# Layer-norm mean and mean-square reductions on the tensor engine moved from plain fp32 to split float32r operands

A Trainium2 kernel in Tile, reviewed for correctness before it was run.

## The reference

~~~python
import jax, jax.numpy as jnp
from jax import lax
import numpy as np
D_MODEL = 1024
BATCH = 1
SEQ = 256
DEPTH = 2
DEC_BATCH = 1
DEC_SEQ = 64
PAST_LEN = 256
CHUNK = 64
HEAD_DIM = 64
A_HEADS = D_MODEL // (2 * HEAD_DIM)
B_HEADS = D_MODEL // (2 * HEAD_DIM)
A_WIDTH = A_HEADS * HEAD_DIM
B_WIDTH = B_HEADS * HEAD_DIM
MIX_WIDTH = A_WIDTH + B_WIDTH
A_PAST_CHUNKS = 8
A_PAST = A_PAST_CHUNKS * CHUNK
A_BAND = A_PAST + CHUNK
REL_CLIP = 128
N_REL = 2 * REL_CLIP + 1
IDX_HEADS = 8
IDX_DIM = 64
TOPK_MAX = 256
Q_BLOCK = CHUNK
ROPE_THETA = 10000.0
D_FF = 4 * D_MODEL
LN_EPS = 1e-5
DN_ALPHA = (2 * DEPTH) ** 0.25
DN_BETA = (8 * DEPTH) ** -0.25
IN_SIZES = (A_WIDTH, A_WIDTH, A_WIDTH, B_WIDTH, B_WIDTH, B_WIDTH, IDX_HEADS * IDX_DIM, IDX_DIM, IDX_HEADS)
IN_WIDTH = 3 * A_WIDTH + 3 * B_WIDTH + IDX_HEADS * IDX_DIM + IDX_DIM + IDX_HEADS
kernel_name = 'hybrid_chunkband_dsa_streaming_encoder_step'
def layer_norm(x, g, b):
    xf = x.astype(jnp.float32)
    mu = jnp.mean(xf, -1, keepdims=True)
    var = jnp.mean(jnp.square(xf - mu), -1, keepdims=True)
    y = (xf - mu) * lax.rsqrt(var + LN_EPS)
    return (y * g.astype(jnp.float32) + b.astype(jnp.float32)).astype(x.dtype)
def rope(x, pos):
    half = x.shape[-1] // 2
    inv = ROPE_THETA ** (-jnp.arange(half, dtype=jnp.float32) / half)
    ang = pos.astype(jnp.float32)[:, None] * inv[None, :]
    shp = (pos.shape[0],) + (1,) * (x.ndim - 3) + (half,)
    cos = jnp.cos(ang).reshape(shp)
    sin = jnp.sin(ang).reshape(shp)
    xf = x.astype(jnp.float32)
    x1, x2 = xf[..., :half], xf[..., half:]
    return jnp.concatenate([x1 * cos - x2 * sin, x2 * cos + x1 * sin], -1).astype(x.dtype)
def project(x, w_in, pos):
    bsz, t = x.shape[0], x.shape[1]
    h = jnp.einsum('btd,de->bte', x, w_in)
    cuts = np.cumsum(IN_SIZES)[:-1].tolist()
    qa, ka, va, qb, kb, vb, qi, ki, wi = jnp.split(h, cuts, axis=-1)
    qa = qa.reshape(bsz, t, A_HEADS, HEAD_DIM)
    ka = ka.reshape(bsz, t, A_HEADS, HEAD_DIM)
    va = va.reshape(bsz, t, A_HEADS, HEAD_DIM)
    qb = rope(qb.reshape(bsz, t, B_HEADS, HEAD_DIM), pos)
    kb = rope(kb.reshape(bsz, t, B_HEADS, HEAD_DIM), pos)
    vb = vb.reshape(bsz, t, B_HEADS, HEAD_DIM)
    qi = rope(qi.reshape(bsz, t, IDX_HEADS, IDX_DIM), pos)
    ki = rope(ki, pos)
    wi = wi * (IDX_HEADS * IDX_DIM) ** -0.5
    return qa, ka, va, qb, kb, vb, qi, ki, wi
def band_bias(table, n_q, n_past):
    dist = jnp.arange(n_q)[:, None] + n_past - jnp.arange(n_past + n_q)[None, :]
    idx = jnp.clip(dist, -REL_CLIP, REL_CLIP) + REL_CLIP
    return table[:, idx].astype(jnp.float32)
def band_attention_prompt(q, k, v, table):
    bsz, s_len, nh, hd = q.shape
    nc = s_len // CHUNK
    pad = jnp.zeros((bsz, A_PAST, nh, hd), k.dtype)
    kp = jnp.concatenate([pad, k], 1)
    vp = jnp.concatenate([pad, v], 1)
    bias = band_bias(table, CHUNK, A_PAST)
    qc = q.reshape(bsz, nc, CHUNK, nh, hd).transpose(1, 0, 2, 3, 4)
    scale = hd ** -0.5
    def one_chunk(args):
        c, qblk = args
        start = c * CHUNK
        kb = lax.dynamic_slice_in_dim(kp, start, A_BAND, axis=1)
        vb = lax.dynamic_slice_in_dim(vp, start, A_BAND, axis=1)
        s = jnp.einsum('bqhd,bkhd->bhqk', qblk, kb, preferred_element_type=jnp.float32) * scale + bias
        kpos = start - A_PAST + jnp.arange(A_BAND)
        s = jnp.where(kpos[None, None, None, :] >= 0, s, -jnp.inf)
        p = jax.nn.softmax(s, axis=-1).astype(vb.dtype)
        return jnp.einsum('bhqk,bkhd->bqhd', p, vb)
    o = lax.map(one_chunk, (jnp.arange(nc), qc))
    return o.transpose(1, 0, 2, 3, 4).reshape(bsz, s_len, nh * hd)
def band_attention_step(q, k_new, v_new, k_cache, v_cache, table):
    bsz, t, nh, hd = q.shape
    p_len = k_cache.shape[1]
    kk = jnp.concatenate([k_cache, k_new], 1)
    vv = jnp.concatenate([v_cache, v_new], 1)
    bias = band_bias(table, t, p_len)
    s = jnp.einsum('bqhd,bkhd->bhqk', q, kk, preferred_element_type=jnp.float32) * hd ** -0.5 + bias
    p = jax.nn.softmax(s, axis=-1).astype(vv.dtype)
    return jnp.einsum('bhqk,bkhd->bqhd', p, vv).reshape(bsz, t, nh * hd)
def sparse_attend(q, k, v, qi, w, ki, q_pos, k_pos, topk):
    adm = (k_pos[None, :] // CHUNK) <= (q_pos[:, None] // CHUNK)
    dots = jnp.einsum('qhd,ld->qhl', qi, ki, preferred_element_type=jnp.float32)
    score = jnp.einsum('qh,qhl->ql', w.astype(jnp.float32), jax.nn.relu(dots))
    score = jnp.where(adm, score, -jnp.inf)
    _, idx = lax.top_k(score, topk)
    valid = jnp.take_along_axis(adm, idx, axis=1)
    kg = k[idx]
    vg = v[idx]
    s = jnp.einsum('qhd,qkhd->qhk', q, kg, preferred_element_type=jnp.float32) * q.shape[-1] ** -0.5
    s = jnp.where(valid[:, None, :], s, -jnp.inf)
    p = jax.nn.softmax(s, axis=-1).astype(vg.dtype)
    return jnp.einsum('qhk,qkhd->qhd', p, vg)
def sparse_attention_prompt(q, k, v, qi, w, ki, pos, topk):
    bsz, s_len, nh, hd = q.shape
    nb = s_len // Q_BLOCK
    pos_blk = pos.reshape(nb, Q_BLOCK)
    def per_seq(args):
        qs, ks, vs, qis, ws, kis = args
        def per_block(a):
            bq, bqi, bw, bpos = a
            return sparse_attend(bq, ks, vs, bqi, bw, kis, bpos, pos, topk)
        o = lax.map(per_block, (qs.reshape(nb, Q_BLOCK, nh, hd),
                                qis.reshape(nb, Q_BLOCK, IDX_HEADS, IDX_DIM),
                                ws.reshape(nb, Q_BLOCK, IDX_HEADS), pos_blk))
        return o.reshape(s_len, nh * hd)
    return lax.map(per_seq, (q, k, v, qi, w, ki))
def sparse_attention_step(q, k_new, v_new, qi, w, ki_new, k_cache, v_cache, ki_cache, topk):
    bsz, t, nh, hd = q.shape
    p_len = k_cache.shape[1]
    kk = jnp.concatenate([k_cache, k_new], 1)
    vv = jnp.concatenate([v_cache, v_new], 1)
    kki = jnp.concatenate([ki_cache, ki_new], 1)
    q_pos = p_len + jnp.arange(t)
    k_pos = jnp.arange(p_len + t)
    def per_seq(args):
        qs, ks, vs, qis, ws, kis = args
        return sparse_attend(qs, ks, vs, qis, ws, kis, q_pos, k_pos, topk)
    o = lax.map(per_seq, (q, kk, vv, qi, w, kki))
    return o.reshape(bsz, t, nh * hd)
def post_sublayers(x, oa, ob, w_out, ln1_g, ln1_b, w_up, w_down, ln2_g, ln2_b):
    mix = jnp.einsum('bte,ed->btd', jnp.concatenate([oa, ob], -1), w_out)
    x = layer_norm(DN_ALPHA * x + mix, ln1_g, ln1_b)
    hid = jnp.square(jax.nn.relu(jnp.einsum('btd,df->btf', x, w_up)))
    ff = jnp.einsum('btf,fd->btd', hid, w_down)
    return layer_norm(DN_ALPHA * x + ff, ln2_g, ln2_b)
def setup_inputs(seed: int = 0) -> dict:
    key = jax.random.key(seed)
    ks = jax.random.split(key, 20)
    f32 = jnp.float32
    a_keep = min(A_PAST, PAST_LEN)
    x_prompt = jax.random.normal(ks[0], (BATCH, SEQ, D_MODEL), f32)
    x_sample = jax.random.normal(ks[1], (DEC_BATCH, DEC_SEQ, D_MODEL), f32)
    cache_a_k = jax.random.normal(ks[2], (DEPTH, DEC_BATCH, a_keep, A_HEADS, HEAD_DIM), f32)
    cache_a_v = jax.random.normal(ks[3], (DEPTH, DEC_BATCH, a_keep, A_HEADS, HEAD_DIM), f32) * DN_BETA
    cache_b_k = jax.random.normal(ks[4], (DEPTH, DEC_BATCH, PAST_LEN, B_HEADS, HEAD_DIM), f32)
    cache_b_v = jax.random.normal(ks[5], (DEPTH, DEC_BATCH, PAST_LEN, B_HEADS, HEAD_DIM), f32) * DN_BETA
    cache_b_kidx = jax.random.normal(ks[6], (DEPTH, DEC_BATCH, PAST_LEN, IDX_DIM), f32)
    v_a0 = 2 * A_WIDTH
    v_b0 = 3 * A_WIDTH + 2 * B_WIDTH
    col_scale = jnp.ones((IN_WIDTH,), f32).at[v_a0:v_a0 + A_WIDTH].set(DN_BETA).at[v_b0:v_b0 + B_WIDTH].set(DN_BETA)
    w_in = jax.random.normal(ks[7], (DEPTH, D_MODEL, IN_WIDTH), f32) * D_MODEL ** -0.5 * col_scale
    rel_bias = jax.random.normal(ks[8], (DEPTH, A_HEADS, N_REL), f32) * 0.5
    w_out = jax.random.normal(ks[9], (DEPTH, MIX_WIDTH, D_MODEL), f32) * MIX_WIDTH ** -0.5 * DN_BETA
    ln1_g = 1.0 + 0.05 * jax.random.normal(ks[10], (DEPTH, D_MODEL), f32)
    ln1_b = 0.02 * jax.random.normal(ks[11], (DEPTH, D_MODEL), f32)
    w_up = jax.random.normal(ks[12], (DEPTH, D_MODEL, D_FF), f32) * D_MODEL ** -0.5 * DN_BETA
    w_down = jax.random.normal(ks[13], (DEPTH, D_FF, D_MODEL), f32) * D_FF ** -0.5 * DN_BETA
    ln2_g = 1.0 + 0.05 * jax.random.normal(ks[14], (DEPTH, D_MODEL), f32)
    ln2_b = 0.02 * jax.random.normal(ks[15], (DEPTH, D_MODEL), f32)
    return {'x_prompt': x_prompt, 'x_sample': x_sample,
            'cache_a_k': cache_a_k, 'cache_a_v': cache_a_v,
            'cache_b_k': cache_b_k, 'cache_b_v': cache_b_v, 'cache_b_kidx': cache_b_kidx,
            'w_in': w_in, 'rel_bias': rel_bias, 'w_out': w_out,
            'ln1_g': ln1_g, 'ln1_b': ln1_b, 'w_up': w_up, 'w_down': w_down,
            'ln2_g': ln2_g, 'ln2_b': ln2_b}
def reference(x_prompt, x_sample, cache_a_k, cache_a_v, cache_b_k, cache_b_v, cache_b_kidx,
              w_in, rel_bias, w_out, ln1_g, ln1_b, w_up, w_down, ln2_g, ln2_b):
    s_len = x_prompt.shape[1]
    t_len = x_sample.shape[1]
    p_len = cache_b_k.shape[2]
    pos_p = jnp.arange(s_len)
    pos_s = p_len + jnp.arange(t_len)
    topk_p = min(TOPK_MAX, s_len // 4)
    topk_s = min(TOPK_MAX, (p_len + t_len) // 4)
    keep_a = min(A_PAST, s_len)
    xp, xs = x_prompt, x_sample
    ak_p, av_p, bk_p, bv_p, bi_p = [], [], [], [], []
    ak_s, av_s, bk_s, bv_s, bi_s = [], [], [], [], []
    for l in range(DEPTH):
        qa, ka, va, qb, kb, vb, qi, ki, wi = project(xp, w_in[l], pos_p)
        oa = band_attention_prompt(qa, ka, va, rel_bias[l])
        ob = sparse_attention_prompt(qb, kb, vb, qi, wi, ki, pos_p, topk_p)
        xp = post_sublayers(xp, oa, ob, w_out[l], ln1_g[l], ln1_b[l], w_up[l], w_down[l], ln2_g[l], ln2_b[l])
        ak_p.append(ka[:, s_len - keep_a:])
        av_p.append(va[:, s_len - keep_a:])
        bk_p.append(kb)
        bv_p.append(vb)
        bi_p.append(ki)
        qa, ka, va, qb, kb, vb, qi, ki, wi = project(xs, w_in[l], pos_s)
        oa = band_attention_step(qa, ka, va, cache_a_k[l], cache_a_v[l], rel_bias[l])
        ob = sparse_attention_step(qb, kb, vb, qi, wi, ki, cache_b_k[l], cache_b_v[l], cache_b_kidx[l], topk_s)
        xs = post_sublayers(xs, oa, ob, w_out[l], ln1_g[l], ln1_b[l], w_up[l], w_down[l], ln2_g[l], ln2_b[l])
        ak_s.append(ka)
        av_s.append(va)
        bk_s.append(kb)
        bv_s.append(vb)
        bi_s.append(ki)
    return (xp, xs,
            jnp.stack(ak_p), jnp.stack(av_p), jnp.stack(bk_p), jnp.stack(bv_p), jnp.stack(bi_p),
            jnp.stack(ak_s), jnp.stack(av_s), jnp.stack(bk_s), jnp.stack(bv_s), jnp.stack(bi_s))
_drawn_inputs = setup_inputs
def setup_inputs(seed=0):
    import zlib
    import numpy as np
    out = dict(_drawn_inputs(seed))
    spreads = {}
    factors = {'cache_a_k': 4.623, 'cache_a_v': 3.633, 'rel_bias': 4.458}
    for name, (base, spread) in spreads.items():
        noise = np.random.default_rng([zlib.crc32(name.encode()), seed]).standard_normal(out[name].shape)
        drawn = base * np.exp(spread * noise) if base else spread * noise
        out[name] = __import__('jax').numpy.asarray(drawn.astype(out[name].dtype))
    for name, factor in factors.items():
        out[name] = (out[name] * factor).astype(out[name].dtype)
    return out
~~~

## The kernel before

This version passed the check below.

~~~python
from contextlib import ExitStack
from functools import partial
import numpy as np
import concourse.bass as bass
import concourse.tile as tile
from concourse import mybir
from concourse._compat import with_exitstack
from concourse.masks import make_identity
F32 = mybir.dt.float32
F32R = mybir.dt.float32r
AF = mybir.ActivationFunctionType
ALU = mybir.AluOpType
P = 128
DEPTH = 2
D = 1024
KD = D // P
TP = 256
TS = 64
T = TP + TS
TX = T + 2
HD = 64
NPAIR = 4
NKEY = 320
PAST = 256
DFF = 4096
NF = DFF // P
ALPHA = (2 * DEPTH) ** 0.25
EPS = 1e-5
WI_SCALE = float(np.float32((8 * 64) ** -0.5))
NEG = -1.0e30
TAKEN = -3.0e38
BARRED = -1.0e38
N_UNIT = 67
N_FIRST = 3
FIRST_W = 72 + 2 * P
N_DIST = 447
AHEAD = 4
N_DEFER = 7
N_OUTER = 2
N_SIDE = 4
N_WARM = 6
N_TAIL = 4
STORE = 10.0
TOKENS = slice(0, P), slice(P, 2 * P), slice(T - P, T)
WAIT = [{"lo": 3.4, "rope": 4.6, "scores": 3.4, "peaks": 0.0, "exps": 1.0, "normalise": 5.6, "turn": 3.0,
         "output": 2.0, "finish": 4.0, "value": 5.2, "keys": 6.0, "dots": 10.8, "clip": 0.0, "weigh": 0.2,
         "pick": 4.0, "a": 5.8, "measure": 6.6, "hidden": 4.4, "na": 3, "nb": 1, "pa": 0, "pb": 1, "turn_a": 8.2,
         "apply": 2.6, "renew": 6.2, "renew2": 1.2},
        {"lo": 3.4, "rope": 6.6, "scores": 5.6, "peaks": 0.0, "exps": 2.6, "normalise": 4.2, "turn": 25.8,
         "output": 3.8, "finish": 3.2, "value": 9.2, "keys": 3.0, "dots": 2.8, "clip": 0.0, "weigh": 2.8,
         "pick": 2.2, "a": 0.0, "measure": 3.2, "hidden": 4.0, "na": 2, "nb": 0, "pa": 0, "pb": 0, "turn_a": 5.0,
         "apply": 2.2, "renew": 8.6, "renew2": 1.2}]
IN_NAMES = ["ki0 qi0 qi3 qi2 qi1 qa0 qa1 va2 ka0 va1 ka1 va3 va0 ka3 qa3 ka2 qa2 qb0 kb0 qb3 kb3 qb1 kb1 kb2 qb2 "
            "vb2 vb3 vb1 vb0",
            "va1 va3 va2 va0 qa1 ka1 ka0 qa0 ki0 qi2 qi1 qi0 kb3 qi3 kb1 qa2 ka2 ka3 qa3 kb0 qb2 kb2 qb1 qb0 qb3 "
            "vb1 vb2 vb3 vb0"]
W_IN_ORDER = [[(n[:2], int(n[2])) for n in names.split()] for names in IN_NAMES]
W_IN_AT = {"qa": 0, "ka": 512, "va": 1024, "qb": 1536, "kb": 2048, "vb": 2560, "qi": 3072}
KI_AT = 3584
N_IN = len(W_IN_ORDER[0])
LAYER_UNITS = N_IN + 8 + 32 + 32
OUT_K_ORDER = list(range(8))
NEXT = 3 * 0.136
TURNED = np.concatenate([np.arange(h + 16 * b, h + 16 * b + 16) for b in range(2) for h in (0, HD // 2)])
PARTNER = [p ^ 16 for p in range(32)]
HALVES = [(h, slice(64 * h, 64 * h + 64)) for h in range(2)]
@with_exitstack
def encoder_step(ctx: ExitStack, tc: tile.TileContext, a: dict):
    nc = tc.nc
    ctx.enter_context(tc.manual_schedule())
    const = ctx.enter_context(tc.tile_pool(name="const", bufs=1))
    sb = ctx.enter_context(tc.tile_pool(name="sb", bufs=1))
    ps = ctx.enter_context(tc.tile_pool(name="ps", bufs=1, space=bass.MemoryType.PSUM))
    def ct(shape, name, dt=F32):
        return const.tile(shape, dt, name=name, tag=name)
    uid = [0]
    def st(shape, tag, bufs, dt=F32):
        uid[0] += 1
        return sb.tile(shape, dt, name=f"{tag}_{uid[0]}", tag=tag, bufs=bufs)
    def acc(tag, bufs):
        uid[0] += 1
        return ps.tile([P, 512], F32, name=f"{tag}_{uid[0]}", tag=tag, bufs=bufs)
    def main_acc():
        return acc("mm", 8 - N_SIDE)
    held = [0]
    def side_banks(n, fn, *args):
        if held[0] + n > N_SIDE:
            later(NEXT, fn, *args)
            return None
        held[0] += n
        return [acc("at", N_SIDE) for _ in range(n)]
    def release(n):
        held[0] -= n
    def unit(dt=F32, w=T):
        return st([P, 3 * P], "u", N_UNIT, dt)[:, :w]
    def temp(tag, bufs):
        return st([P, T], tag, bufs)
    clock = [0.0]
    agenda = []
    def later(dt, fn, *args):
        agenda.append((clock[0] + dt, len(agenda), fn, args))
    def advance(dt):
        clock[0] += dt
        while agenda:
            i = min(range(len(agenda)), key=lambda i: agenda[i][0])
            if agenda[i][0] > clock[0]:
                break
            _, _, fn, args = agenda.pop(i)
            fn(*args)
    def put(out, t):
        later(STORE, nc.sync.dma_start, out, t)
    def flush():
        while agenda:
            advance(NEXT)
    units = []
    for i in range(DEPTH):
        at_ki = W_IN_ORDER[i].index(("ki", 0))
        units += [(i, None if s == at_ki else s - (s > at_ki)) for s in range(LAYER_UNITS)]
    raw = {}
    split = {}
    at = {"raw": 0, "split": 0}
    def load_raw(i):
        l, c = units[i]
        if c is None:
            t = st([P, 2, KD, P], "raw", 3)
            nc.sync.dma_start(t[:, 0, :, :72], a["w_ki"][l])
            raw[i] = t[:, 0, :, :72]
        elif c % 2 == 0:
            t = st([P, 2, KD, P], "raw", 3)
            if i < N_FIRST + 4:
                for n in range(2):
                    nc.sync.dma_start(t[:, n], a["w_all"][l, c // 2, :, n])
            else:
                nc.sync.dma_start(t, a["w_all"][l, c // 2])
            raw[i] = t[:, 0]
            raw[i + 1] = t[:, 1]
    def need_raw(upto):
        while at["raw"] <= min(upto, len(units) - 1):
            load_raw(at["raw"])
            at["raw"] += 1
    def prefetch(upto):
        while at["split"] <= min(upto, len(units) - 1):
            i = at["split"]
            while i not in raw:
                advance(NEXT)
            w = raw.pop(i)
            n = w.shape[2]
            hi = st([P, KD, P], "wh", 5, F32R)[:, :, :n]
            lo = st([P, KD, P], "wl", 5, F32R)[:, :, :n]
            nc.scalar.activation(hi, w, AF.Copy)
            split[i] = (hi, lo)
            at["split"] += 1
            later(WAIT[l]["lo"], split_rest, i, hi, lo, w)
    def split_rest(i, hi, lo, w):
        nc.vector.tensor_tensor(lo, w, hi.bitcast(F32), op=ALU.subtract)
        whole.add(i)
        if units[i][1] is None or units[i][1] % 2:
            need_raw(i + 3)
    def until(ready):
        while not ready():
            advance(NEXT)
    def mm3(out, i, k, xh, xl, first, last):
        until(lambda: i in whole)
        hi, lo = split[i]
        nc.tensor.matmul(out, hi[:, k], xh, start=first, stop=False)
        nc.tensor.matmul(out, hi[:, k], xl, start=False, stop=False)
        nc.tensor.matmul(out, lo[:, k], xh, start=False, stop=last)
        advance(NEXT)
    x = ct([P, KD, T], "x")
    ident = ct([P, P], "ident")
    mean_w = ct([P, P], "mean_w")
    eps = ct([P, 1], "eps")
    rope = ct([P, 4, T], "rope")
    ln = ct([P, DEPTH, 4, KD], "ln")
    nc.gpsimd.memset(mean_w, -1.0 / D)
    xs = [(unit(F32R), unit(F32R)) for _ in range(KD)]
    fw = [unit(w=FIRST_W) for _ in range(KD)]
    fh, fl = st([P, KD, FIRST_W], "rh", 1, F32R), st([P, KD, FIRST_W], "rl", 1, F32R)
    for i, (c0, c1) in enumerate(((0, 72), (72, 72 + P), (72 + P, FIRST_W))):
        split[i] = fh[:, :, c0:c1], fl[:, :, c0:c1]
    at["raw"], at["split"] = N_FIRST, N_FIRST
    whole = set(range(N_FIRST))
    cuts = [slice(0, 1), slice(1, 2)] + [slice(k, k + 2) for k in range(2, KD, 2)]
    for k in range(2):
        nc.scalar.dma_start(fw[k], a["w_first"][:, k])
    for g in cuts:
        nc.sync.dma_start(x[:, g], a["xT"][:, g])
        for k in range(max(g.start, 2), g.stop):
            nc.sync.dma_start(fw[k], a["w_first"][:, k])
    need_raw(5)
    nc.sync.dma_start(rope, a["rope"])
    nc.sync.dma_start(ln, a["ln"])
    make_identity(nc, ident)
    nc.gpsimd.memset(eps, EPS)
    warm = main_acc()
    for _ in range(N_WARM):
        nc.tensor.matmul(warm[:, :P], mean_w, mean_w, start=True, stop=True)
    for k in range(KD):
        nc.scalar.activation(xs[k][0], x[:, k], AF.Copy)
        if k == 0:
            nc.vector.tensor_copy(fh[:, k], fw[k])
        else:
            nc.scalar.activation(fh[:, k], fw[k], AF.Copy)
        nc.vector.tensor_tensor(xs[k][1], x[:, k], xs[k][0].bitcast(F32), op=ALU.subtract)
        nc.vector.tensor_tensor(fl[:, k], fw[k], fh[:, k].bitcast(F32), op=ALU.subtract)
    fresh = set(range(KD))
    rh, rl = [st([P, KD, FIRST_W], t, 1, F32R)[:, :, :TX] for t in ("rh", "rl")]
    stats = []
    def project(i, defer, *uses):
        prefetch(i + len(uses) - 1 + AHEAD)
        accs = []
        for n in range(len(uses)):
            accs.append(main_acc()[:split[i + n][0].shape[2]])
        for k in range(KD):
            until(lambda: k in (norm.ready if defer else fresh))
            if i == 0:
                for part, of in ((0, 0), (0, 1), (1, 0)):
                    for n, p in enumerate(accs):
                        nc.tensor.matmul(p[:, :T], split[n][part][:, k], xs[k][of], start=k == 0 and part + of == 0,
                                         stop=k == KD - 1 and part == 1)
                advance(N_FIRST * NEXT)
                continue
            for n, p in enumerate(accs):
                if defer:
                    mm3(p[:, :TX], i + n, k, rh[:, k], rl[:, k], k == 0, k == KD - 1)
                else:
                    mm3(p[:, :T], i + n, k, *xs[k], k == 0, k == KD - 1)
        def settle(p, use):
            if not stats:
                later(NEXT, settle, p, use)
                return
            n = p.shape[0]
            mu, rstd = stats
            c, u = st([P, 1], "c", 6)[:n], temp("z", 3)[:n]
            nc.vector.scalar_tensor_tensor(u, mu[:n], p[:, T:T + 1], p[:, :T], op0=ALU.mult, op1=ALU.add)
            nc.vector.tensor_copy(c, p[:, T + 1:TX])
            nc.vector.tensor_tensor(u, u, rstd[:n], op=ALU.mult)
            later(NEXT, use, (u, c))
        for p, use in zip(accs, uses):
            if defer:
                settle(p, use)
            else:
                use((p[:, :T], None))
    def evacuate(dst, src, scale=1.0):
        s, b = src
        if b is None:
            nc.scalar.activation(dst, s, AF.Copy, scale=scale)
        elif scale != 1.0:
            nc.vector.tensor_scalar(dst, s, b, scale, op0=ALU.add, op1=ALU.mult)
        else:
            nc.scalar.activation(dst, s, AF.Identity, bias=b, scale=scale)
    def rotate(t, f, c):
        sw = unit()
        nc.vector.stream_shuffle(sw, f, PARTNER)
        nc.vector.tensor_tensor(t, f, rope[:, c], op=ALU.mult)
        nc.vector.tensor_tensor(sw, sw, rope[:, c + 1], op=ALU.mult)
        nc.vector.tensor_tensor(t, t, sw, op=ALU.add)
    def roped(t, src, c, out, then):
        f = unit()
        evacuate(f, src)
        def turn():
            rotate(t, f, c)
            if out is not None:
                put(out, t)
            then()
        later(WAIT[l]["rope"], turn)
    def value(v, src, out, then):
        f = unit()
        evacuate(f, src)
        put(out, f)
        def turn():
            got = side_banks(1, turn)
            if not got:
                return
            pt = got[0]
            release(1)
            for c, n in ((0, P), (1, P), (2, TS)):
                nc.tensor.transpose(pt[:n, c * P:(c + 1) * P], f[:, c * P:c * P + n], ident)
            nc.scalar.activation(v[:, 0:2], pt[:, 0:2 * P].rearrange("p (c d) -> p c d", c=2), AF.Copy)
            nc.scalar.activation(v[:TS, 2], pt[:TS, 2 * P:3 * P], AF.Copy)
            then()
        later(WAIT[l]["value"], turn)
    def bias_tiles(l, j):
        e = a["rel"]
        bp, bs = [unit(w=3 * P) for _ in range(2)], unit()
        for h in range(2):
            off = e.offset + (l * 8 + 2 * j + h) * N_DIST
            for dst, at0, n, m in ((bp[h][:, 0:P], 192, P, P), (bp[h][:, P:], 64, P, 2 * P),
                                   (bs[64 * h:64 * h + 64], 0, TS, NKEY)):
                nc.gpsimd.dma_start(dst, bass.AP(tensor=e.tensor, offset=off + at0, ap=[[1, n], [1, m]]))
        return bp, bs
    def sample_blocks(f, at, keep):
        other = f[:, (at + 64 if keep == 0 else at - 64):][:, :64]
        here = f[:, at:at + 64]
        mine, rest = HALVES[keep][1], HALVES[1 - keep][1]
        nc.gpsimd.tensor_copy(other[rest], here[rest])
        nc.gpsimd.memset(here[rest], 0.0)
        nc.gpsimd.memset(other[mine], 0.0)
    class Pair:
        def __init__(self, l, br, j, add):
            self.qf, self.k, self.v = unit(w=3 * P), unit(), unit(w=3 * P).rearrange("p (c d) -> p c d", c=3)
            self.o = unit(F32R), unit(F32R)
            self.flip = br == "a"
            self.q = self.qf[:, 64:] if self.flip else self.qf[:, :T]
            self.qs = self.qf[:, :P] if self.flip else self.qf[:, 2 * P:]
            nc.gpsimd.memset(self.v[TS:, 2], 0.0)
            self.add = add
            self.kc, self.vc = unit(w=PAST), unit(w=PAST).rearrange("p (c d) -> p c d", c=2)
            nc.gpsimd.dma_start(self.kc, a["kc" + br][l, j])
            nc.gpsimd.dma_start(self.vc, a["vc" + br][l, j])
            self.cols = (slice(192, T), slice(64, 192), slice(0, 64)) if self.flip else (
                slice(0, P), slice(P, 2 * P), slice(TP, T))
            self.have = set()
            self.done = False
        def got(self, what):
            self.have.add(what)
            if what == "q":
                sample_blocks(self.qf, 64 if self.flip else 2 * P, 1 if self.flip else 0)
            if what in "qk" and {"q", "k"} <= self.have:
                later(WAIT[l]["scores"], self.scores)
            if {"v", "p"} <= self.have:
                later(WAIT[l]["output"], self.output)
        def scores(self):
            if not self.add:
                later(NEXT, self.scores)
                return
            q, k = self.q, self.k
            t0, t1, ts = self.cols
            banks = side_banks(3, self.scores)
            if not banks:
                return
            for t, c0, c1 in ((t0, 0, P), (t1, P, 3 * P)):
                for h, r in HALVES:
                    nc.tensor.matmul(banks[h][:, c0:c1], q[r, t], k[r, 0:c1 - c0], start=True, stop=True)
            for keys, c0, c1 in ((self.kc, 0, PAST), (k[:, TP:T], PAST, NKEY)):
                nc.tensor.matmul(banks[2][:, c0:c1], self.qs, keys, start=True, stop=True)
            if self.flip:
                for b in self.add[0]:
                    nc.gpsimd.memset(b[64:P, 64:P], NEG)
                    nc.gpsimd.memset(b[64:P, 5 * 64:6 * 64], NEG)
            later(WAIT[l]["peaks"], self.peaks, banks)
        def peaks(self, banks):
            add_p, add_s = self.add
            self.sp = [unit(w=3 * P) for _ in range(2)]
            self.ss = unit()
            self.mx, self.sums = st([P, 5], "mx", 3), st([P, 5], "sums", 3)
            self.parts = []
            for h in range(2):
                for c0, c1 in ((0, P), (P, 3 * P)):
                    self.parts.append((self.sp[h][:, c0:c1], banks[h][:, c0:c1], add_p[h][:, c0:c1]))
            self.parts.append((self.ss, banks[2][:, :NKEY], add_s))
            for i, (dst, s, add) in enumerate(self.parts):
                nc.vector.tensor_tensor_reduce(dst, s, add, scale=1.0, scalar=-3.0e38, op0=ALU.add, op1=ALU.max,
                                               accum_out=self.mx[:, i:i + 1])
            release(3)
            nc.vector.tensor_scalar(self.mx, self.mx, -1.0, None, op0=ALU.mult)
            later(WAIT[l]["exps"], self.exps)
        def exps(self):
            for i, (p, _, _) in enumerate(self.parts):
                nc.scalar.activation(p, p, AF.Exp, bias=self.mx[:, i:i + 1], scale=1.0,
                                     accum_out=self.sums[:, i:i + 1])
            later(WAIT[l]["normalise"], self.normalise)
        def normalise(self):
            nc.vector.reciprocal(self.sums, self.sums)
            for i, (p, _, _) in enumerate(self.parts):
                if i < WAIT[l]["na" if self.flip else "nb"]:
                    nc.scalar.activation(p, p, AF.Copy, scale=self.sums[:, i:i + 1])
                else:
                    nc.vector.tensor_scalar(p, p, self.sums[:, i:i + 1], None, op0=ALU.mult)
            later(WAIT[l]["turn_a" if self.flip else "turn"], self.turn)
        def turn(self):
            banks = side_banks(3, self.turn)
            if not banks:
                return
            release(3)
            self.pt = []
            for h, (p, t) in enumerate(zip((*self.sp, self.ss), banks)):
                pt = unit(w=3 * P)
                if h == 2:
                    nc.gpsimd.memset(pt[TS:, 2 * P:], 0.0)
                for c, n in ((0, P), (1, P), (2, P if h < 2 else TS)):
                    nc.tensor.transpose(t[:n, c * P:(c + 1) * P], p[:, c * P:c * P + n], ident)
                if h < WAIT[l]["pa" if self.flip else "pb"]:
                    nc.vector.tensor_copy(pt, t[:, :3 * P])
                elif h < 2:
                    nc.scalar.activation(pt, t[:, :3 * P], AF.Copy)
                else:
                    nc.scalar.activation(pt[:, :2 * P], t[:, :2 * P], AF.Copy)
                    nc.scalar.activation(pt[:TS, 2 * P:], t[:TS, 2 * P:3 * P], AF.Copy)
                self.pt.append(pt)
            self.got("p")
        def output(self):
            t0, t1, ts = self.cols
            got = side_banks(1, self.output)
            if not got:
                return
            v, vc, pt, p = self.v, self.vc, self.pt, got[0]
            for t, c, n, first, last in ((t0, 0, 0, True, True), (t1, 0, 1, True, False), (t1, 1, 2, False, True)):
                for h, r in HALVES:
                    nc.tensor.matmul(p[r, t], v[:, c, r], pt[h][:, n * P:(n + 1) * P], start=first, stop=last)
            for c, vals in enumerate((vc[:, 0], vc[:, 1], v[:, 2])):
                for h, r in HALVES:
                    nc.tensor.matmul(p[r, ts], vals[:, r], pt[2][:, c * P + 64 * h:c * P + 64 * h + 64],
                                     start=c == 0, stop=c == 2)
            later(WAIT[l]["finish"], self.finish, p)
        def finish(self, p):
            pv = p[:, T - 1::-1] if self.flip else p[:, :T]
            nc.scalar.activation(self.o[0], pv, AF.Copy)
            nc.vector.tensor_tensor(self.o[1], pv, self.o[0].bitcast(F32), op=ALU.subtract)
            release(1)
            self.done = True
    class Index:
        def __init__(self, l):
            self.l = l
            self.qf = [unit(w=3 * P) for _ in range(4)]
            self.q = [q[:, :T] for q in self.qf]
            self.kx = unit(w=PAST)
            nc.gpsimd.dma_start(self.kx, a["kidx"][l])
            self.mask = []
            self.k = self.w = None
            self.weighed = 0
        def keys(self, src):
            self.kw, self.kd = unit(w=3 * P), unit()
            evacuate(self.kw[:72, :T], src)
            nc.gpsimd.tensor_copy(self.kw[:72, T:], self.kw[:72, TP:T])
            for h in range(2):
                nc.scalar.activation(self.kd[64 * h:64 * h + 64], self.kw[0:64, :T], AF.Copy)
            later(WAIT[l]["keys"], self.turn)
        def turn(self):
            self.k = unit()
            rotate(self.k, self.kd, 0)
            put(a["o_ki"][self.l], self.k[0:64])
            self.weights()
        def weights(self):
            got = side_banks(1, self.weights)
            if not got:
                return
            release(1)
            kw, pw = self.kw, got[0]
            for c in range(3):
                nc.tensor.transpose(pw[:, 72 * c:72 * c + 72], kw[:72, c * P:(c + 1) * P], ident[:72, :72])
            self.w = st([P, 20], "wi", 1)
            cols = pw[:, 0:216].rearrange("p (c n) -> p c n", c=3)[:, :, 64:72]
            nc.vector.tensor_scalar(self.w[:, 0:16].rearrange("p (c n) -> p c n", c=2), cols[:, 0:2], WI_SCALE, None,
                                    op0=ALU.mult)
            for h, r in HALVES:
                nc.vector.tensor_scalar(self.w[r, 16:20], cols[r, 2, h::2], WI_SCALE, None, op0=ALU.mult)
            self.sp, self.ss = unit(w=3 * P), unit()
            self.cuts = ((self.sp, 0, P), (self.sp, P, 3 * P), (self.ss, 0, NKEY))
        def got(self, j):
            sample_blocks(self.qf[j], 2 * P, 0)
            later(WAIT[l]["dots"], self.dots, j)
        def dots(self, j):
            if self.k is None:
                later(NEXT, self.dots, j)
                return
            q, k = self.q[j], self.k
            banks = side_banks(3, self.dots, j)
            if not banks:
                return
            for c0, c1, t in ((0, P, slice(0, P)), (P, 3 * P, slice(P, 2 * P))):
                for h, r in HALVES:
                    nc.tensor.matmul(banks[h][:, c0:c1], q[r, t], k[r, 0:c1 - c0], start=True, stop=True)
            for keys, c0, c1 in ((self.kx, 0, PAST), (k[:, TP:T], PAST, NKEY)):
                nc.tensor.matmul(banks[2][:, c0:c1], self.qf[j][:, 2 * P:], keys, start=True, stop=True)
            later(WAIT[l]["clip"], self.clip, j, banks)
        def clip(self, j, banks):
            parts = [unit(w=3 * P), unit(w=3 * P), unit()]
            for r, p in zip(parts, banks):
                nc.scalar.activation(r, p[:, :r.shape[1]], AF.Relu)
            release(3)
            later(WAIT[l]["weigh"], self.weigh, j, parts)
        def weigh(self, j, parts):
            if self.w is None:
                later(NEXT, self.weigh, j, parts)
                return
            for h in range(2):
                for i in range(3 if h == 0 else 2):
                    sc, c0, c1 = self.cuts[i]
                    n = 8 * i + (j if i == 2 else 2 * j + h)
                    w, r = self.w[:, n:n + 1], parts[2 if i == 2 else h][:, c0:c1]
                    if self.weighed == 0 and h == 0:
                        nc.vector.tensor_scalar(sc[:, c0:c1], r, w, None, op0=ALU.mult)
                    else:
                        nc.vector.scalar_tensor_tensor(sc[:, c0:c1], r, w, sc[:, c0:c1], op0=ALU.mult, op1=ALU.add)
            self.weighed += 1
            if self.weighed == 4:
                nc.vector.memset(self.sp[0:64, 64:P], BARRED)
                nc.vector.memset(self.sp[0:64, 5 * 64:6 * 64], BARRED)
                other = unit()
                for h, r in HALVES:
                    nc.scalar.activation(other[r], self.ss[64 - 64 * h:128 - 64 * h], AF.Copy)
                later(NEXT, self.fold, other)
        def fold(self, other):
            nc.vector.tensor_tensor(self.ss, self.ss, other, op=ALU.add)
            self.pick(0)
        def pick(self, n):
            now = [c for c, rounds in zip(self.cuts, (8, 8, 10)) if n < rounds]
            tops = [st([P, 8], "m8", 4) for _ in now]
            for m8, (sc, c0, c1) in zip(tops, now):
                nc.vector.max(m8, sc[:, c0:c1])
            for m8, (sc, c0, c1) in zip(tops, now):
                nc.vector.match_replace(out=sc[:, c0:c1], in_to_replace=m8, in_values=sc[:, c0:c1], imm_value=TAKEN)
            if n < 9:
                later(WAIT[l]["pick"], self.pick, n + 1)
                return
            for sc in (self.sp, self.ss):
                nc.vector.tensor_scalar(sc, sc, -2.0e38, NEG, op0=ALU.is_gt, op1=ALU.mult)
            self.mask += [(self.sp, self.sp), self.ss]
    class Norm:
        def __init__(self, l, which, ahead):
            self.g, self.b = ln[:, l, 2 * which], ln[:, l, 2 * which + 1]
            self.ahead = ahead
            self.s1, self.s2 = temp("s1", 1), temp("s2", 1)
            self.left = KD
            self.ready = set()
            self.done = set()
            if ahead:
                gb = ln[:, l, 2 * which:2 * which + 2].rearrange("p a k -> p k a")
                nc.scalar.activation(rh[:, :, T:TX], gb, AF.Copy)
                nc.vector.tensor_tensor(rl[:, :, T:TX], gb, rh[:, :, T:TX].bitcast(F32), op=ALU.subtract)
        def add(self, m, psum):
            r = x[:, m]
            nc.vector.scalar_tensor_tensor(r, r, ALPHA, psum, op0=ALU.mult, op1=ALU.add)
            if self.ahead:
                nc.scalar.activation(rh[:, m, :T], r, AF.Copy, scale=self.g[:, m:m + 1])
            sq = self.s2 if self.left == KD and m == 0 else temp("sq", 2)
            nc.scalar.activation(sq, r, AF.Square)
            later(NEXT, self.sum, m, sq)
        def sum(self, m, sq):
            r = x[:, m]
            if self.ahead:
                nc.vector.scalar_tensor_tensor(rl[:, m, :T], r, self.g[:, m:m + 1], rh[:, m, :T].bitcast(F32),
                                               op0=ALU.mult, op1=ALU.subtract)
            self.ready.add(m)
            if self.left == KD:
                nc.vector.tensor_copy(self.s1, r)
            else:
                nc.vector.tensor_tensor(self.s1, self.s1, r, op=ALU.add)
                nc.vector.tensor_tensor(self.s2, self.s2, sq, op=ALU.add)
            self.left -= 1
            if self.ahead and not self.left:
                later(WAIT[l]["measure"], self.measure)
        def measure(self):
            got = side_banks(2, self.measure)
            if not got:
                return
            release(2)
            pm, pe = got
            nc.tensor.matmul(pm[:, :T], mean_w, self.s1, start=True, stop=True)
            nc.tensor.matmul(pe[:, :T], mean_w, self.s2, start=True, stop=True)
            self.mu, self.rstd = temp("mu", 1), temp("rstd", 1)
            nc.scalar.activation(self.rstd, pm[:, :T], AF.Square)
            nc.scalar.activation(self.mu, pm[:, :T], AF.Copy)
            nc.vector.tensor_tensor(self.rstd, pe[:, :T], self.rstd, op=ALU.add)
            nc.scalar.activation(self.rstd, self.rstd, AF.Sqrt, bias=eps, scale=-1.0)
            nc.vector.reciprocal(self.rstd, self.rstd)
            stats[:] = [self.mu, self.rstd]
        def apply(self, k, to=None):
            r = x[:, k:k + 2]
            for s, op in ((self.mu, ALU.add), (self.rstd, ALU.mult)):
                nc.vector.tensor_tensor(r, r, s[:, None].to_broadcast([P, 2, T]), op=op)
            later(WAIT[l]["apply"], self.scale, k, to)
        def scale(self, k0, to):
            for k in (k0, k0 + 1):
                g, b = self.g[:, k:k + 1], self.b[:, k:k + 1]
                nc.scalar.activation(x[:, k], x[:, k], AF.Identity, bias=b, scale=g)
                self.done.add(k)
            if to is not None:
                for k in (k0, k0 + 1):
                    nc.scalar.activation(to[k][0], x[:, k], AF.Copy)
                later(WAIT[l]["apply"], self.rest, k0, to)
        def rest(self, k0, to):
            for k in (k0, k0 + 1):
                nc.vector.tensor_tensor(to[k][1], x[:, k], to[k][0].bitcast(F32), op=ALU.subtract)
                fresh.add(k)
    class LastNorm(Norm):
        def __init__(self, l, which):
            super().__init__(l, which, False)
            self.rg = st([P, KD, FIRST_W], "rh", 1)[:, :, :T]
            self.g_row = st([P, KD, FIRST_W], "rl", 1)[0:1, 0:4].rearrange("p k t -> p (k t)")[:, :D]
            nc.sync.dma_start(self.g_row, a["g_last"])
            self.ones = unit(w=P)
            nc.gpsimd.memset(self.ones, 1.0)
        def add(self, m, psum):
            if m < KD - 1:
                super().add(m, psum)
            else:
                self.finish(psum)
        def sum(self, m, sq):
            super().sum(m, sq)
            nc.scalar.activation(self.rg[:, m], x[:, m], AF.Copy, scale=self.g[:, m:m + 1])
        def finish(self, psum):
            m, g, b, rg = KD - 1, self.g, self.b, self.rg
            r, sq = x[:, m], temp("sq", 2)
            on_pe = range(N_TAIL)
            pc, pm, pr = side_banks(3, None)
            banks = {}
            def centre(k, part):
                if part == 0:
                    banks[k] = main_acc()[:, :T]
                    nc.tensor.matmul(banks[k], ident, rg[:, k], start=True, stop=False)
                else:
                    nc.tensor.matmul(banks[k], self.g_row[:, k * P:(k + 1) * P], mu, start=False, stop=True)
            def gather(c0, part, first=False, last=False):
                for i, t in enumerate(TOKENS):
                    nc.tensor.matmul(pc[:, c0 + i:c0 + i + 1], part[:, t], mean_w[:, 0:1], start=first and i == 0,
                                     stop=last and i == 2)
            gather(3, self.s2, first=True)
            centre(0, 0)
            nc.vector.scalar_tensor_tensor(r, r, ALPHA, psum, op0=ALU.mult, op1=ALU.add)
            nc.scalar.activation(sq, r, AF.Square)
            nc.vector.tensor_tensor(self.s1, self.s1, r, op=ALU.add)
            gather(0, self.s1)
            gather(3, sq, last=True)
            nc.tensor.matmul(pm[:, :T], mean_w, self.s1, start=True, stop=True)
            mu, w, v = temp("mu", 1)[0:1], st([P, 3], "mx", 3), st([P, 3], "sums", 3)
            nc.scalar.activation(w, pc[:, 0:3], AF.Square)
            nc.scalar.activation(rg[:, m], r, AF.Copy, scale=g[:, m:m + 1])
            nc.vector.tensor_tensor(v, pc[:, 3:6], w, op=ALU.add)
            nc.scalar.activation(v, v, AF.Sqrt, bias=eps, scale=-1.0)
            nc.scalar.activation(mu, pm[0:1, :T], AF.Copy)
            off_pe = [k for k in range(KD) if k not in on_pe]
            def take_mean(k):
                nc.vector.scalar_tensor_tensor(rg[:, k], pm[:, :T], g[:, k:k + 1], rg[:, k], op0=ALU.mult, op1=ALU.add)
            nc.vector.reciprocal(v, v)
            d = temp("rstd", 1)
            nc.vector.tensor_tensor(d[:, :2 * P].rearrange("p (c d) -> p c d", c=2),
                                    ident[:, None].to_broadcast([P, 2, P]),
                                    v[:, 0:2, None].to_broadcast([P, 2, P]), op=ALU.mult)
            nc.scalar.activation(d[:, 2 * P:T], ident[:, 64:P], AF.Copy, scale=v[:, 2:3])
            for k in off_pe:
                take_mean(k)
            centre(1, 0)
            nc.tensor.matmul(pr[:, :T], self.ones, d, start=True, stop=True)
            centre(0, 1)
            centre(1, 1)
            for k in on_pe[2:]:
                centre(k, 0)
                centre(k, 1)
            rstd = temp("sq", 2)
            nc.scalar.activation(rstd, pr[:, :T], AF.Copy)
            for k in off_pe + list(on_pe):
                pair = (banks[k], rstd) if k in banks else (rg[:, k], pr[:, :T])
                nc.vector.tensor_tensor(x[:, k], *pair, op=ALU.mult)
                nc.scalar.activation(x[:, k], x[:, k], AF.Identity, bias=b[:, k:k + 1])
                nc.sync.dma_start(a["o_y"][:, k], x[:, k])
            release(3)
    norm = None
    for l in range(DEPTH):
        base = l * LAYER_UNITS
        index = Index(l)
        pairs = {}
        def take(name, j, src):
            if name == "ki":
                index.keys(src)
            elif name == "qi":
                roped(index.q[j], src, 0, None, lambda: index.got(j))
            else:
                p, kind, br = pairs[name[1], j], name[0], name[1]
                if kind == "v":
                    value(p.v, src, a["o_" + name][l, j], lambda: p.got("v"))
                elif br == "b":
                    roped(getattr(p, kind), src, 2 if kind == "q" else 0, a["o_kb"][l, j] if kind == "k" else None,
                          lambda: p.got(kind))
                elif kind == "q":
                    evacuate(p.q, (src[0][:, T - 1::-1], src[1]), scale=HD ** -0.5)
                    later(WAIT[l]["a"] - WAIT[l]["scores"] if kind == "k" else 0, p.got, kind)
                else:
                    evacuate(p.k, src)
                    put(a["o_ka"][l, j], p.k)
                    later(WAIT[l]["a"] - WAIT[l]["scores"] if kind == "k" else 0, p.got, kind)
        uses = []
        for s, (name, j) in enumerate(W_IN_ORDER[l]):
            br = name[1]
            if name[1] in "ab" and (br, j) not in pairs:
                pairs[br, j] = Pair(l, br, j, bias_tiles(l, j) if br == "a" else index.mask)
            uses.append(partial(take, name, j))
            if l > 0 or s > N_FIRST - 2:
                project(base + s + 1 - len(uses), l > 0 and s < N_DEFER, *uses)
                uses = []
        wo = base + N_IN
        stats.clear()
        norm = Norm(l, 0, True)
        prefetch(wo + AHEAD)
        accs = [main_acc() for _ in range(N_OUTER)]
        order = [pairs["ab"[k // 4], k % 4] for k in OUT_K_ORDER]
        for i, k in enumerate(OUT_K_ORDER):
            until(lambda: order[i].done)
            for m in range(N_OUTER):
                mm3(accs[m][:, :T], wo + m, k, *order[i].o, i == 0, i == KD - 1)
        for m in range(KD):
            if m < N_OUTER:
                p = accs[m]
            else:
                prefetch(wo + m + AHEAD)
                p = main_acc()
                for i, k in enumerate(OUT_K_ORDER):
                    mm3(p[:, :T], wo + m, k, *order[i].o, i == 0, i == KD - 1)
            norm.add(m, p[:, :T])
        hid = {}
        def hidden(f, src):
            u, b = src
            hh, hl = unit(F32R), unit(F32R)
            nc.scalar.activation(u, u, AF.Relu, bias=b)
            nc.scalar.activation(hh, u, AF.Square)
            later(WAIT[l]["hidden"], hidden_rest, f, u, hh, hl)
        def hidden_rest(f, u, hh, hl):
            h = temp("h", 2)
            nc.vector.tensor_tensor(h, u, u, op=ALU.mult)
            nc.vector.tensor_tensor(hl, h, hh.bitcast(F32), op=ALU.subtract)
            hid[f] = hh, hl
        project(wo + KD, True, partial(hidden, 0), partial(hidden, 1))
        for f in range(2, NF):
            project(wo + KD + f, True, partial(hidden, f))
        wd = wo + KD + NF
        final = l == DEPTH - 1
        before = norm
        for m in range(KD):
            if m % 2 == 0:
                later(2.0, before.apply, m)
            p = main_acc()
            for c in range(4):
                prefetch(wd + 4 * m + c + AHEAD)
                for k in range(KD):
                    until(lambda: KD * c + k in hid)
                    mm3(p[:, :T], wd + 4 * m + c, k, *hid[KD * c + k], c + k == 0, c == 3 and k == KD - 1)
            if m == 0:
                norm = LastNorm(l, 1) if final else Norm(l, 1, True)
                stats.clear()
            until(lambda: m in before.done)
            norm.add(m, p[:, :T])
        if not final:
            fresh.clear()
            xs = [(unit(F32R), unit(F32R)) for _ in range(KD)]
            def renew(k, norm=norm, to=xs):
                if stats:
                    norm.apply(k, to)
                else:
                    later(NEXT, renew, k)
            for k in range(0, KD, 2):
                later(WAIT[l]["renew"] + WAIT[l]["renew2"] * k, renew, k)
    flush()
def rope_tables():
    half = HD // 2
    inv = np.float32(10000.0) ** (-np.arange(half, dtype=np.float32) / np.float32(half))
    ang = np.arange(T, dtype=np.float32)[None, :] * inv.astype(np.float32)[:, None]
    c, s = np.cos(ang).astype(np.float32), np.sin(ang).astype(np.float32)
    cos = np.concatenate([c, c, c, c], 0)
    sin = np.concatenate([-s, s, -s, s], 0)
    scale = np.float32(HD ** -0.5)
    rows = np.concatenate([TURNED, HD + TURNED])
    return np.ascontiguousarray(np.stack([cos, sin, cos * scale, sin * scale], 1)[rows])
def lay_out(i):
    c = np.ascontiguousarray
    xt = np.concatenate([i["x_prompt"][0], i["x_sample"][0]], 0)
    out = {"xT": c(xt.T.reshape(KD, P, T).transpose(1, 0, 2)), "rope": rope_tables()}
    w = i["w_in"].reshape(DEPTH, KD, P, -1)
    order = np.arange(w.shape[-1])
    for at, n in ((W_IN_AT["qb"], 8), (W_IN_AT["kb"], 8), (W_IN_AT["qi"], 8), (KI_AT, 1)):
        order[at:at + n * HD] = (at + HD * np.arange(n)[:, None] + TURNED).ravel()
    w = w[..., order]
    out["w_ki"] = c(w[:, :, :, KI_AT:KI_AT + 72].transpose(0, 2, 1, 3))
    def blocks(w, starts):
        b = np.stack([w[:, :, :, s:s + P] for s in starts], 1)
        return b.transpose(0, 1, 3, 2, 4)
    starts = [[W_IN_AT[n] + P * j for n, j in order if n != "ki"] for order in W_IN_ORDER]
    parts = [np.concatenate([blocks(w[l:l + 1], starts[l]) for l in range(DEPTH)])]
    parts.append(blocks(i["w_out"].reshape(DEPTH, KD, P, D), range(0, D, P)))
    parts.append(blocks(i["w_up"].reshape(DEPTH, KD, P, DFF), range(0, DFF, P)))
    wd = i["w_down"].reshape(DEPTH, 4, KD, P, KD, P).transpose(0, 4, 1, 3, 2, 5)
    parts.append(wd.reshape(DEPTH, 32, P, KD, P))
    wa = np.concatenate(parts, 1)
    out["w_all"] = c(wa.reshape(DEPTH, 50, 2, P, KD, P).transpose(0, 1, 3, 2, 4, 5))
    out["w_first"] = c(np.concatenate([out["w_ki"][0], out["w_all"][0, 0, :, 0], out["w_all"][0, 0, :, 1]], 2))
    for br in "ab":
        k = i[f"cache_{br}_k"][:, 0]
        if br == "b":
            k = k[..., TURNED]
        out["kc" + br] = c(k.reshape(DEPTH, PAST, NPAIR, P).transpose(0, 2, 3, 1))
        v = i[f"cache_{br}_v"][:, 0]
        out["vc" + br] = c(v.reshape(DEPTH, 2, P, NPAIR, P).transpose(0, 3, 2, 1, 4))
    ki = i["cache_b_kidx"][:, 0][..., TURNED].transpose(0, 2, 1)
    out["kidx"] = c(np.concatenate([ki, ki], 1))
    r = i["rel_bias"]
    out["rel"] = c(np.concatenate([np.repeat(r[:, :, 256:], N_DIST - 256, 2), r[:, :, :0:-1]], 2))
    lns = np.stack([i["ln1_g"], i["ln1_b"], i["ln2_g"], i["ln2_b"]], 1)
    out["g_last"] = c(i["ln2_g"][DEPTH - 1:])
    out["ln"] = c(lns.reshape(DEPTH, 4, KD, P).transpose(3, 0, 1, 2))
    return out
_OUTS = {
    "o_y": (P, KD, T),
    "o_ka": (DEPTH, NPAIR, P, T), "o_va": (DEPTH, NPAIR, P, T),
    "o_kb": (DEPTH, NPAIR, P, T), "o_vb": (DEPTH, NPAIR, P, T),
    "o_ki": (DEPTH, HD, T),
}
def kernel(**inputs):
    import concourse.bacc as bacc
    from concourse.bass_utils import run_bass_kernel_spmd
    arrays = lay_out({k: np.asarray(v) for k, v in inputs.items()})
    nc = bacc.Bacc("TRN2", target_bir_lowering=False, num_devices=1, dynamic_dma_scratch_size=4096)
    aps = {}
    for name, v in arrays.items():
        aps[name] = nc.dram_tensor(name, v.shape, mybir.dt.from_np(v.dtype), kind="ExternalInput").ap()
    for name, shape in _OUTS.items():
        aps[name] = nc.dram_tensor(name, shape, F32, kind="ExternalOutput").ap()
    with tile.TileContext(nc) as tc:
        encoder_step(tc, aps)
    r = run_bass_kernel_spmd(nc, [arrays], core_ids=[0]).results[0]
    c = np.ascontiguousarray
    y = np.asarray(r["o_y"]).transpose(1, 0, 2).reshape(D, T).T
    out = [c(y[None, :TP]), c(y[None, TP:])]
    heads = {}
    for n in ("ka", "va", "kb", "vb"):
        heads[n] = np.asarray(r["o_" + n]).reshape(DEPTH, 8, HD, T).transpose(0, 3, 1, 2)[:, None]
    heads["ki"] = np.asarray(r["o_ki"]).transpose(0, 2, 1)[:, None]
    back = np.argsort(TURNED)
    for n in ("kb", "ki"):
        heads[n] = heads[n][..., back]
    order = ("ka", "va", "kb", "vb", "ki")
    return tuple(out + [c(heads[n][:, :, :TP]) for n in order] + [c(heads[n][:, :, TP:]) for n in order])
~~~

## The change

The three layer norms that run ahead of a projection reduce `s1` and `s2` over partitions with an fp32 matmul against a constant -1/D matrix. The change splits each sum into a float32r high part and a float32r remainder, as the kernel already does for weights and activations. It then accumulates two float32r matmuls per sum against a float32r copy of the matrix. The aim is to shorten the tensor-engine work on the norm's critical path while keeping fp32-grade statistics.

~~~diff
--- before.py
+++ after.py
@@ -168,8 +168,9 @@
         advance(NEXT)
     x = ct([P, KD, T], "x")
     ident = ct([P, P], "ident")
     mean_w = ct([P, P], "mean_w")
+    mean_r = ct([P, P], "mean_r", F32R)
     eps = ct([P, 1], "eps")
     rope = ct([P, 4, T], "rope")
     ln = ct([P, DEPTH, 4, KD], "ln")
     nc.gpsimd.memset(mean_w, -1.0 / D)
@@ -202,8 +203,9 @@
         else:
             nc.scalar.activation(fh[:, k], fw[k], AF.Copy)
         nc.vector.tensor_tensor(xs[k][1], x[:, k], xs[k][0].bitcast(F32), op=ALU.subtract)
         nc.vector.tensor_tensor(fl[:, k], fw[k], fh[:, k].bitcast(F32), op=ALU.subtract)
+    nc.scalar.activation(mean_r, mean_w, AF.Copy)
     fresh = set(range(KD))
     rh, rl = [st([P, KD, FIRST_W], t, 1, F32R)[:, :, :TX] for t in ("rh", "rl")]
     stats = []
     def project(i, defer, *uses):
@@ -539,17 +541,24 @@
                 nc.vector.tensor_tensor(self.s1, self.s1, r, op=ALU.add)
                 nc.vector.tensor_tensor(self.s2, self.s2, sq, op=ALU.add)
             self.left -= 1
             if self.ahead and not self.left:
+                self.parts = []
+                for s in (self.s1, self.s2):
+                    hi, lo = unit(F32R), unit(F32R)
+                    nc.scalar.activation(hi, s, AF.Copy)
+                    nc.vector.tensor_tensor(lo, s, hi.bitcast(F32), op=ALU.subtract)
+                    self.parts.append((hi, lo))
                 later(WAIT[l]["measure"], self.measure)
         def measure(self):
             got = side_banks(2, self.measure)
             if not got:
                 return
             release(2)
             pm, pe = got
-            nc.tensor.matmul(pm[:, :T], mean_w, self.s1, start=True, stop=True)
-            nc.tensor.matmul(pe[:, :T], mean_w, self.s2, start=True, stop=True)
+            for p, (hi, lo) in zip(got, self.parts):
+                nc.tensor.matmul(p[:, :T], mean_r, hi, start=True, stop=False)
+                nc.tensor.matmul(p[:, :T], mean_r, lo, start=False, stop=True)
             self.mu, self.rstd = temp("mu", 1), temp("rstd", 1)
             nc.scalar.activation(self.rstd, pm[:, :T], AF.Square)
             nc.scalar.activation(self.mu, pm[:, :T], AF.Copy)
             nc.vector.tensor_tensor(self.rstd, pe[:, :T], self.rstd, op=ALU.add)
~~~

## The check

The check is the build for the chip, then a run in the instruction-level simulator with its race detector on. The run must end, and the outputs must be finite and agree with the reference within bounds. The ways it can end:

A. it passes
B. a data race: two accesses to the same memory (SBUF, PSUM or DRAM) that nothing orders, a PSUM bank conflict among them
C. a semaphore race: a wait that different increments can meet, or an increment or clear that is not ordered with a wait and can change what the wait sees
D. deadlock or hang: instructions wait on each other for ever, whether the build finds the cycle, the simulator stops, or the run times out
E. NaN or inf turns up in an output or on the way
F. wrong values: finite, but they differ from the reference by more than the check allows
G. a read of memory that was never written or still holds another tile's data, or an access out of bounds
H. the build refuses the kernel: no space, an operand or instruction that the hardware rules do not allow, or a check of the builder such as low-precision accumulation
I. the chip stops the program with an error

## The review, before the run

**Operands and dtypes.** `mean_r` is declared `F32R` and written by `nc.scalar.activation(mean_r, mean_w, AF.Copy)`. The parts are written by an ACT copy into `hi` and a DVE subtract into `lo`, both `F32R`. This is the producer pattern that `xs` and the weights already use, so both matmul operands are produced as float32r. The shapes are a 128x128 stationary operand and a 128x320 moving operand into `p[:, :T]`, which is 1280 bytes of a 2 KiB bank. `mm3` already uses comparable sizes.

**Ordering of `mean_r`.** `mean_w` is memset by GpSimd at the start, and `mean_r` is filled after the input-splitting loop. Its first reader is `measure`, far later in program order. All of these are tracked tiles, so their semaphores are generated. `mean_w` stays live for the warm-up and `LastNorm`.

**Ordering of the parts.** The split sits after the last `self.s1` and `self.s2` adds in `sum`, under `if self.ahead and not self.left`. It therefore runs once per norm, on complete sums. `measure` is queued after it, so `self.parts` always exists. `LastNorm` passes `ahead=False` and keeps its own fp32 path, so it never touches `parts`. Reads of `s1` and `s2` move from PE to ACT and DVE; both tags have one buffer, and the next norm's first write waits on those readers.

**PSUM.** `zip(got, self.parts)` gives one bank per sum. Each bank holds one group, `start=True` then `start=False, stop=True`, and the two groups never share a bank. The ACT and DVE reads of `pm` and `pe` follow as before. Bank accounting is unchanged at two taken and two released.

**Slots of tag `u` (67).** This is the place that deserves the least trust, because 32 hidden blocks times two parts already hold 64 slots. Four more tiles live from the last `sum` until `measure`.
- For `Norm(l, 0, True)`, the last `add` follows the final `w_out` matmul, so all sixteen `o` tiles have had their last read. Hidden tiles need `stats`, which `measure` sets, so no `hid` tile exists before the four die.
- For `Norm(0, 1, True)`, the last `sum` runs after every down-projection matmul has been emitted, so the 64 hidden tiles are finished in program order. Layer 1 has then opened `kx` and, per band pair, three bias tiles plus `v`, `kc` and `vc`. `measure` comes 6.6 clock units later, at about two 3.26-unit projections. With three pairs open that is 1 + 18 + 4 = 23 tiles.
- The new `xs` tiles are written only after `stats` exists.

The peak therefore does not move. Slot waits refer only to earlier instructions, so the emitted order adds no cycle.

**SBUF space.** Constants before the change are about 16.7 KB per partition. The work pool is 67 x 1536 = 102,912, raw 24,576, the split weights 40,960, `rh` and `rl` 20,992, eleven 1280-byte temporaries, and small tiles, for about 204,100 bytes. The total is near 220,800, and 512 more makes 221,312. The SBUF page of the Trainium skill gives 224 KiB active per partition less the descriptor scratch. With `dynamic_dma_scratch_size=4096` that leaves 225,280, if the scratch counts per partition. It fits with about 4 KB spare.

**Numerics.** -1/1024 is a power of two, so `mean_r` is exact. `hi + lo` recovers the sum to about fp32 precision, and the dropped residue is far below the error that `mm3` already carries. The signs are unchanged: `pm` is minus the mean and `pe` is minus the mean square. The only amplifier is layer 1's top-k choice, where a last-bit shift could swap a near-tied key; that chance is small.

**Uninitialised reads.** `unit(F32R)` is cut to `T` columns, all written before the matmul reads them. No new partial tile appears.

**Agenda.** No delay was added or moved, so the emission order of everything else is unchanged.

A 0.93, B 0.01, C 0.005, D 0.015, E 0.005, F 0.015, G 0.005, H 0.014, I 0.001

Forecast: A

## The result

The version deadlocked.

~~~text
DeadlockException: Deadlock detected!
Tile wh_1312_7112 (needed by I-7114, InstActivation from kernel.py::150) is waiting for a slot of tag 'wh' of pool 'sb' (bufs=5); all of that tag's slots are held by wh_1292_6961, wh_1297_6999, wh_1301_7035, wh_1306_7073, wh_1310_7109.
Tile raw_1351_7299 (needed by I-7300, InstDMACopy from kernel.py::134) is waiting for a slot of tag 'raw' of pool 'sb' (bufs=3); all of that tag's slots are held by raw_1304_7043, raw_1316_7121, raw_1321_7160.
If the tiles on a line above must be live at the same time, raise bufs= for their tag or give some of them another tag.
  line 816, in kernel: with tile.TileContext(nc) as tc:
~~~

## Why

The fault is one new line in `sum` and where it falls in ScalarE's order: `nc.scalar.activation(hi, s, AF.Copy)`. It closes a cycle in layer 1, at `project(wo + KD, True, partial(hidden, 0), partial(hidden, 1))`.

**Which tiles these are.** `prefetch` makes a `wh` and then a `wl` tile per unit. Each out-projection trip from m = 3 on makes those two, one bank and one `sq`, plus sometimes a `raw`.
- wh_1292, wh_1297, wh_1301 and wh_1306 have the spacing of trips m = 4 to 7, so they are units wo+8 to wo+11.
- wh_1310 and wh_1312 are two numbers apart. The call after trip m = 7 is the two-use project, which prefetches two units in a row, so they are wo+12 and wo+13.
- 1314 and 1315 are its two banks, and raw_1316 follows from wo+11's `split_rest`.
- 1317 to 1320 are the four new units. The next raw is raw_1321, with exactly these four numbers between it and raw_1316.

A rough count of tiles puts layer 0's copy of this place near 500, so number 1312 belongs to layer 1.

**Code order.**
1. `project` calls `prefetch(i + len(uses) - 1 + AHEAD)`, which reaches i+5. I-7114, the copy into wh_1312, is emitted here. With `"wh", 5` it needs the slot of wh_1292, unit i itself, whose matmuls come later in the code.
2. The first `mm3` advances 0.408 and the last `sum` fires. Its `hi` copies therefore stand behind I-7114 on ScalarE.
3. Layer 1 has `"measure": 3.2`, so `measure` is due at 0.408 + 3.2 = 3.608. The ninth `mm3` reaches 3.672, and the measure matmuls go out there.
4. The `mm3` order is k, then unit. After nine, unit wo+8 still owes k = 5, 6 and 7, and these stand behind the measure matmuls on TensorE.

**The cycle.** The measure matmuls wait for `hi`. `hi` waits behind I-7114. I-7114 waits for the last reader of wh_1292. That reader waits behind the measure matmuls.

Before the change, the measure matmuls read `s1`, `s2` and the constant `mean_w`. VectorE finished the two sums from ScalarE work emitted before I-7114, so the same slot wait resolved.

The `raw` line is a consequence. raw_1304 holds units wo+12 and wo+13, and I-7114 has not yet read its second half.

Layer 0 escapes because its `"measure": 6.6` puts `measure` at 7.008, past all sixteen `mm3` (6.528).

**Repair.** None is shown. The smallest is to make the high part on VectorE, with `nc.vector.tensor_copy(hi, s)` in place of the ScalarE copy (not run). The `hi` and `lo` that the measure matmuls read then come from VectorE work emitted before wo+13's `split_rest`, so the edge through I-7114 is gone and this cycle is broken. The code already writes float32r this way: `nc.vector.tensor_copy(fh[:, k], fw[k])`.

A layer 1 `measure` delay above 5.304 would also put `measure` after wo+8's last matmul (not run), but it leaves the hazard to a tuning constant. A sixth `wh` buffer costs 4096 bytes, more than the review's estimate of spare space.

`mean_r`, its fill and the two-matmul accumulation are not at fault.

**Not settled.** No run shows whether the values agree once it builds, or whether a further cycle lies behind this one.

## On a chip

The builder refuses the kernel, so no program reaches a chip. An instruction stream in this order would hang there too: by the Trainium skill's PSUM page ScalarE's queue is strict FIFO and matmuls start in program order, so neither engine could step around its wait. This rests on that page and the code; no chip run is shown.

## The review in hindsight

The step that went wrong is "Slot waits refer only to earlier instructions, so the emitted order adds no cycle." It was taken as a general rule and not checked against `prefetch`. That function writes a weight tile ahead of use, and at the two-use project it goes five units ahead with five `wh` buffers. The slot it needs is held by a unit whose matmuls are emitted afterwards.

The review counted SBUF slots only for tag `u`, where the new parts live. It noted that reads of `s1` and `s2` "move from PE to ACT and DVE", but did not ask what already stood in ScalarE's queue ahead of the new copies. Listing ScalarE and TensorE order around `project(wo + KD, ...)` with layer 1's `"measure": 3.2` would have shown the measure matmuls before k = 5 to 7.

It also gave 6.6 as the delay after `Norm(0, 1, True)`. `sum` reads `WAIT[l]` when it fires, and by then `l` is 1, so the delay is 3.2. That slip is not the cause. "No delay was added or moved" was true, but a new dependence under old delays was enough.

## What to carry to other kernels

When a change puts a new engine between a producer and an existing consumer, list what already stands ahead of the new instruction in that engine's in-order queue, and what each of those waits for. Under `tc.manual_schedule`, a prefetch whose depth reaches the buffer count waits on readers that come later in the code, so anything queued behind it on the same engine must not feed the work that precedes those readers. Check this at the widest call whose own units all hold `wh` buffers, here the project with two uses, and with every layer's delays, because hand-set delays decide which matmul comes first.
